# A change to a kernel

A Trainium2 kernel in Tile. Each change is traced through the code before it is run; then its result is given, and at the end why.

## The inputs

From the reference program:

~~~python
D_MODEL = 1024
BATCH = 1
SEQ = 2048
DEPTH = 1
CHUNK = 64
D_MIX = 2 * D_MODEL
SSD_WIDTH = D_MIX // 2
SSD_HEAD_DIM = 64
SSD_HEADS = SSD_WIDTH // SSD_HEAD_DIM
SSD_GROUPS = 2
SSD_STATE = 128
SSD_CONV = 4
SSD_XBC = SSD_WIDTH + 2 * SSD_GROUPS * SSD_STATE
ML_WIDTH = D_MIX - SSD_WIDTH
ML_HEADS = 8
ML_HEAD_DIM = ML_WIDTH // ML_HEADS
ML_CONV = 4
IN_COLS = (SSD_WIDTH + SSD_XBC + SSD_HEADS) + (4 * ML_WIDTH + 2 * ML_HEADS)
MOE_GROUPS = 4
EXPERTS_PER_GROUP = 8
N_EXPERTS = MOE_GROUPS * EXPERTS_PER_GROUP
TOP_K = 2
D_EXPERT = D_MODEL // 2
EPS = 1e-6
STAB_INIT = -1e30
kernel_name = "hybrid_ssd_mlstm_hiermoe_block"
_drawn_inputs = setup_inputs
def setup_inputs(seed: int = 0) -> dict:
    key = jax.random.key(seed)
    ks = jax.random.split(key, 26)
    nrm = lambda k, s, sc: jax.random.normal(k, s, jnp.float32) * sc
    dt0 = jnp.exp(jax.random.uniform(ks[6], (DEPTH, SSD_HEADS), jnp.float32, math.log(1e-3), math.log(1e-1)))
    return {
        "x": jax.random.normal(ks[0], (BATCH, SEQ, D_MODEL), jnp.float32),
        "norm1_w": 1.0 + nrm(ks[1], (DEPTH, D_MODEL), 0.02),
        "w_in": nrm(ks[2], (DEPTH, D_MODEL, IN_COLS), D_MODEL ** -0.5),
        "ssd_conv_w": nrm(ks[3], (DEPTH, SSD_CONV, SSD_XBC), SSD_CONV ** -0.5),
        "ssd_conv_b": nrm(ks[4], (DEPTH, SSD_XBC), 0.02),
        "ssd_dt_bias": dt0 + jnp.log(-jnp.expm1(-dt0)),
        "ssd_a_log": jnp.log(jax.random.uniform(ks[5], (DEPTH, SSD_HEADS), jnp.float32, 1.0, 16.0)),
        "ssd_d": 1.0 + nrm(ks[7], (DEPTH, SSD_HEADS), 0.1),
        "ssd_norm_w": 1.0 + nrm(ks[8], (DEPTH, SSD_WIDTH), 0.02),
        "ml_conv_w": nrm(ks[9], (DEPTH, ML_CONV, 2 * ML_WIDTH), ML_CONV ** -0.5),
        "ml_conv_b": nrm(ks[10], (DEPTH, 2 * ML_WIDTH), 0.02),
        "ml_i_bias": nrm(ks[11], (DEPTH, ML_HEADS), 0.1),
        "ml_f_bias": 3.0 + 3.0 * jax.random.uniform(ks[12], (DEPTH, ML_HEADS), jnp.float32),
        "ml_norm_w": 1.0 + nrm(ks[13], (DEPTH, ML_WIDTH), 0.02),
        "w_out": nrm(ks[14], (DEPTH, D_MIX, D_MODEL), D_MIX ** -0.5),
        "norm2_w": 1.0 + nrm(ks[15], (DEPTH, D_MODEL), 0.02),
        "router_g_w": nrm(ks[16], (DEPTH, D_MODEL, MOE_GROUPS), D_MODEL ** -0.5),
        "router_g_b": nrm(ks[17], (DEPTH, MOE_GROUPS), 0.01),
        "router_e_w": nrm(ks[18], (DEPTH, D_MODEL, N_EXPERTS), D_MODEL ** -0.5),
        "router_e_b": nrm(ks[19], (DEPTH, N_EXPERTS), 0.01),
        "exp_w_gate": nrm(ks[20], (DEPTH, N_EXPERTS, D_MODEL, D_EXPERT), D_MODEL ** -0.5),
        "exp_w_up": nrm(ks[21], (DEPTH, N_EXPERTS, D_MODEL, D_EXPERT), D_MODEL ** -0.5),
        "exp_w_down": nrm(ks[22], (DEPTH, N_EXPERTS, D_EXPERT, D_MODEL), D_EXPERT ** -0.5),
        "norm_f_w": 1.0 + nrm(ks[23], (D_MODEL,), 0.02),
    }
def setup_inputs(seed=0):
    import zlib
    import numpy as np
    out = dict(_drawn_inputs(seed))
    spreads = {}
    factors = {'ssd_norm_w': 10.332,
     'ml_conv_b': 4.011,
     'ml_i_bias': 64.0,
     'ml_norm_w': 16.059,
     'router_g_b': 28.155,
     'router_e_b': 19.045,
     'norm_f_w': 8.469,
     'norm2_w': 4.923}
    for name, (base, spread) in spreads.items():
        noise = np.random.default_rng([zlib.crc32(name.encode()), seed]).standard_normal(out[name].shape)
        drawn = base * np.exp(spread * noise) if base else spread * noise
        out[name] = __import__('jax').numpy.asarray(drawn.astype(out[name].dtype))
    for name, factor in factors.items():
        out[name] = (out[name] * factor).astype(out[name].dtype)
    return out
~~~

## The kernel

This version passes the check below. Parts that the changes do not touch are left out, as marked.

~~~python
from contextlib import ExitStack
from itertools import chain, islice
import concourse.bass as bass
import concourse.tile as tile
from concourse import mybir
from concourse._compat import with_exitstack
F32 = mybir.dt.float32
F32R = mybir.dt.float32r
I32 = mybir.dt.int32
U32 = mybir.dt.uint32
AF = mybir.ActivationFunctionType
OP = mybir.AluOpType
PSUM = bass.MemoryType.PSUM
DRAM = bass.MemoryType.DRAM
D = 1024
S = 2048
T = 512
NB = S // T
L = 128
NC = T // L
KD = D // 128
SH = 16
MH = 8
NE = 32
ASIDE = (4, 5, 6, 7, 24, 25, 26, 27)
NG = 4
NL = NE + NG
GE = NE // NG
FE = 512
EPS = 1e-6
NEG = -1e30
Z0, X0, B0, DT0, Q0, K0, V0, O0, I0 = 0, 1024, 2048, 2560, 2576, 3600, 4624, 5648, 6672
# ... lines 33 to 41 stand in the diff
def bc(ap, shape):
    return ap.to_broadcast(shape)
@with_exitstack
def hybrid_block_kernel(ctx, tc, x, norm1_w, w_in, ssd_conv_w, ssd_conv_b, ssd_dt_bias, ssd_a_log,
                        ssd_d, ssd_norm_w, ml_conv_w, ml_conv_b, ml_i_bias, ml_f_bias, ml_norm_w,
                        w_out, norm2_w, router_g_w, router_g_b, router_e_w, router_e_b,
                        exp_w_gate, exp_w_up, exp_w_down, norm_f_w, out, nblk=NB, dbg=None):
    nc = tc.nc
    V, A, G, PE = nc.vector, nc.scalar, nc.gpsimd, nc.tensor
    dbg = dbg or {}
    consts = ctx.enter_context(tc.tile_pool(name="consts", bufs=1))
    dram = ctx.enter_context(tc.tile_pool(name="dram", bufs=1, space=DRAM))
    x1d = dram.tile([S, D], F32, name="x1d")
    accd = dram.tile([S, D], F32, name="accd")
    rx, mx = ExitStack(), ExitStack()
    rt = rx.enter_context(tc.tile_pool(name="rt", bufs=1, side="right"))
    ps_s = ctx.enter_context(tc.tile_pool(name="ps_s", bufs=2, space=PSUM))
    ps_y = ctx.enter_context(tc.tile_pool(name="ps_y", bufs=2, space=PSUM))
    pers = mx.enter_context(tc.tile_pool(name="pers", bufs=1))
    hp = mx.enter_context(tc.tile_pool(name="hp", bufs=2))
    ring = mx.enter_context(tc.tile_pool(name="ring", bufs=6))
    blk = mx.enter_context(tc.tile_pool(name="blk", bufs=1))
    gcol = mx.enter_context(tc.tile_pool(name="gcol", bufs=2))
    wp = mx.enter_context(tc.tile_pool(name="wp", bufs=2))
    tmp = mx.enter_context(tc.tile_pool(name="tmp", bufs=2))
    ps_acc = mx.enter_context(tc.tile_pool(name="ps_acc", bufs=4, space=PSUM))
    def sc(shape, name):
        return ps_s.tile(shape, F32, name=name, tag="sc")
    def x_load(b):
        xt = []
        for i in range(4):
            if i % 2 == 0:
                xi = ring.tile([128, 2, D], F32, name="xi", tag="ring")
            nc.sync.dma_start(xi[:, i % 2, :], x[b * T + i * 128:b * T + i * 128 + 128, :])
            xt.append(xi[:, i % 2, :])
        return xt
    x0 = x_load(0)
    it = tmp.tile([128, 128], I32, name="it", tag="ta")
    G.iota(it, pattern=[[1, 128]], base=0, channel_multiplier=-1)
    ident = consts.tile([128, 128], F32, name="ident")
    V.tensor_scalar(ident, it, 0.0, None, op0=OP.is_equal)
    tri = pers.tile([128, 128], F32, name="tri")
    V.tensor_scalar(tri, it, 0.0, None, op0=OP.is_ge)
    neg = pers.tile([128, 128], F32, name="neg")
    V.tensor_scalar(neg, tri, 1.0, -NEG, op0=OP.subtract, op1=OP.mult)
    ones = consts.tile([128, 128], F32, name="ones")
    V.memset(ones, 1.0)
    selA = pers.tile([128, 24], F32R, name="selA")
    V.tensor_tensor(selA[:, 0:16], ident[:, 0:16], ident[:, 32:48], op=OP.add)
    V.tensor_tensor(selA[:, 16:24], ident[:, 64:72], ident[:, 96:104], op=OP.add)
    selB = pers.tile([128, 8], F32R, name="selB")
    V.tensor_tensor(selB, ident[:, 0:8], ident[:, 32:40], op=OP.add)
    tris = consts.tile([128, 128], F32, name="tris")
    V.tensor_scalar(tris, it, 0.0, None, op0=OP.is_gt)
    eio = consts.tile([128, NE], F32, name="eio")
    G.iota(eio, pattern=[[1, NE]], base=0, channel_multiplier=0, allow_small_or_imprecise_dtypes=True)
    gio = consts.tile([128, NE], F32, name="gio")
    G.iota(gio, pattern=[[1, NG], [0, NE // NG]], base=0, channel_multiplier=0,
           allow_small_or_imprecise_dtypes=True)
    tio = consts.tile([128, S // 128], F32, name="tio")
    G.iota(tio, pattern=[[128, S // 128]], base=0, channel_multiplier=1, allow_small_or_imprecise_dtypes=True)
    lst = dram.tile([NL * S, 8], I32, name="lst")
    ohs = consts.tile([128, NL], F32, name="ohs")
    V.memset(ohs, 0.0)
    eti = consts.tile([128, 2, NE], I32, name="eti")
    etf = consts.tile([128, 2, 3, NE], F32, name="etf")
    enz = consts.tile([128, 4, 3, 8], I32, name="enz")
    slz = consts.tile([128, 4, 3], I32, name="slz")
    cnt = consts.tile([1, 2 * NL + 2], I32, name="cnt")
    pcol = consts.tile([128, 172], F32, name="pcol")
    gb = pers.tile([128, 32], F32, name="gb")
    coef = pers.tile([128, 24], F32, name="coef")
    dco = pers.tile([128, SH], F32, name="dco")
    wg = pers.tile([128, KD, 64], F32R, name="wg")
    selg = pers.tile([64, 32], F32, name="selg")
    V.tensor_tensor(selg, ident[0:64, 0:32], ident[0:64, 32:64], op=OP.add)
    wr = consts.tile([128, KD, 36], F32, name="wr")
    rb = consts.tile([128, 36], F32, name="rb")
    CW_S, CW_M, CB_S, CB_M, N1, NS, NM, N2 = 0, 48, 112, 124, 140, 148, 156, 164
    if True:
        rows = tmp.tile([128, 2, 128], F32, name="rows", tag="th", bufs=3)
        V.memset(rows, 0.0)
        def prow(at, src, n):
            r, j = at % 124, at // 124
            G.dma_start(rows[r:r + n, j, :], src)
# ... lines 127 to 150 left out
        wgr = tmp.tile([128, KD, 32], F32, name="wgr", tag="cacc")
# ... lines 152 to 154 left out
        for k in range(KD):
# ... lines 156 to 163 left out
        for k in range(KD):
            V.tensor_scalar(wr[:, k, :], wr[:, k, :], pcol[:, N2 + k:N2 + k + 1], None, op0=OP.mult)
    def rsqrt_steps(pool, o, v, n, pool_engine=False):
# ... lines 167 to 171 left out
        for i in range(3):
            if pool_engine:
                G.tensor_tensor(t, r, r, op=OP.mult)
                G.tensor_tensor(t, t, v, op=OP.mult)
                G.tensor_scalar(t, t, -0.5, 1.5, op0=OP.mult, op1=OP.add)
                G.tensor_tensor(o, t, r, op=OP.mult)
# ... lines 178 to 190 left out
    G.memset(hist, 0.0)
    st = pers.tile([128, 2, T], F32, name="st")
    G.memset(st, 0.0)
    cst = pers.tile([128, MH, 129], F32, name="cst")
    G.memset(cst, 0.0)
# ... lines 196 to 211 left out
    def wpieces(w, r0, nk, c0, scale=None):
        for kp in range(nk // 2):
            raw = wp.tile([128, 2, T], F32, name="raw", tag="raw")
            a = r0 + kp * 256
            loads.append(nc.sync.dma_start(raw, w[a:a + 256, c0:c0 + T].rearrange("(k p) c -> p k c", p=128)))
# ... lines 217 to 224 left out
    def product(kind, w, r0, nk, c0, src, scale=None, side=iter(())):
        acc = accs()
        ps = wpieces(w, r0, nk, c0, scale)
        for k0 in range(0, nk, 2):
            two = [next(ps), next(ps)]
            for i in range(4):
                s = slice(i * 128, i * 128 + 128)
                for k, whi, wlo in two:
# ... lines 233 to 243 left out
    def conv(ps, ct, dest):
# ... lines 245 to 247 left out
        G.tensor_copy(raw[:, 0:3], hist[:, ct, :])
        A.copy(raw[:, 3:], ps)
        h = G.tensor_copy(hist[:, ct, :], raw[:, T:T + 3])
# ... lines 251 to 257 left out
        if aside:
            A.activation(t, raw[:, 0:T], AF.Identity, scale=w[0])
            G.tensor_tensor(a, a, t, op=OP.add)
# ... lines 261 to 273 left out
    def h_prep(xt, hs):
# ... lines 275 to 277 left out
        two = [[hp.tile([128, 4, T], F32R, name=n, tag=n) for n in ("hh", "hl")] for q in range(2)]
        hs += [[t[:, k % 4, :] for t in two[k // 4]] for k in range(KD)]
# ... lines 280 to 284 left out
        V.tensor_scalar(sst, sst, 1.0 / D, EPS, op0=OP.mult, op1=OP.add)
        rsqrt(gcol, rst, sst, 4)
        for i in range(4):
# ... lines 288 to 291 left out
            for q in range(2):
# ... lines 293 to 296 left out
                hh, hl = (a[:, :, i * 128:i * 128 + 128] for a in two[q])
                split(hh, hl, tp)
                yield
    def gates1(hs, to):
        gp = ps_y.tile([64, T], F32, name="gp", tag="py")
        for k in range(KD):
            for n in range(2):
                PE.matmul(gp, wg[:, k, :], hs[k][n], start=k + n == 0, stop=k + n == KD)
# ... lines 305 to 319 left out
        A.activation(sy, sy, AF.Exp, scale=-1.0)
# ... lines 321 to 419 left out
    def route(b, r, alloc=None):
# ... lines 421 to 425 left out
        V.tensor_scalar(sq, sq, 1.0 / D, EPS, op0=OP.mult, op1=OP.add)
# ... lines 427 to 491 left out
        if alloc:
# ... lines 493 to 496 left out
            for t in range(2):
# ... lines 498 to 500 left out
                V.tensor_tensor(eti[:, t], etf[:, t, 0], pe[:, t, 0], op=OP.add)
# ... lines 502 to 508 left out
        G.memset(en, 0)
# ... lines 510 to 531 left out
    def enlist(en, sl, i, n):
        d = G.indirect_dma_start(out=lst, out_offset=bass.IndirectOffsetOnAxis(ap=sl[:, i, n:n + 1], axis=0),
# ... lines 534 to 537 left out
        scat.append(d)
# ... lines 539 to 543 left out
    def scaled(x1, alloc):
        for n in range(2):
            n2 = alloc([128, T], F32, name="n2", tag="cacc")
            nc.sync.dma_start(n2, norm2_w[:, n * T:n * T + T].to_broadcast([128, T]))
            for i in range(4):
                xh = x1[:, i, n * T:n * T + T]
                G.tensor_tensor(xh, xh, n2, op=OP.mult)
                yield
    def routed(b, x1, rs):
        yield from route_half(1, x1, rs, tmp.tile)
        _, en, sl = route(b, rs)
        todo.extend((en, sl, i, n) for i in range(4) for n in range(3))
# ... lines 556 to 560 left out
    def moe(x1, x1s, rs):
        me = ExitStack()
        wr_ = me.enter_context(tc.tile_pool(name="m_raw", bufs=RAW, reuse_waits="tile"))
        wk = me.enter_context(tc.tile_pool(name="m_w", bufs=WK, reuse_waits="tile"))
        pa = me.enter_context(tc.tile_pool(name="m_pa", bufs=4, space=PSUM, reuse_waits="tile"))
        seq = list(range(NE))
        lows = []
        def piece(raw):
# ... lines 569 to 572 left out
            if len(lows) < FIRST:
                lows.append(low)
# ... lines 575 to 577 left out
        def load(w, e, r, c):
            raw = wr_.tile([128, 2, T], F32, name="mraw", tag="mraw")
            w = w[e] if isinstance(e, int) else w[bass.ds(e, 1)].rearrange("o r c -> (o r) c")
            loads.append(nc.sync.dma_start(raw, w[r:r + 256, c:c + T].rearrange("(k p) c -> p k c", p=128)))
            return raw
        def up_loads(e):
            for kp in range(KD // 2):
# ... lines 585 to 594 left out
        def stream():
            yield from up_loads(seq[0])
            for i, e in enumerate(seq):
                if i == NE - 2:
                    yield from down_loads(e)
                    yield from up_loads(seq[i + 1])
                    continue
                if i + 1 < NE:
                    yield from up_loads(seq[i + 1])
                yield from down_loads(e)
        ahead, raws, rest = [], [], stream()
        def begin(n):
            raws.extend(islice(rest, n))
        def feed(n):
            n = max(n, 0)
            begin(max(n - len(raws), 0))
            ahead.extend(map(piece, raws[:n]))
# ... lines 612 to 617 left out
        xgs = [me.enter_context(tc.tile_pool(name="m_g%d" % t, bufs=1, reuse_waits="tile")).tile([128, D], F32, name="xg%d" % t)
               for t in range(2)]
        for t in xgs:
            G.memset(t, 0.0)
        with tc.tile_pool(name="m_r", bufs=2, side="right", reuse_waits="tile") as mr:
            whole(route_half(1, x1, rs, mr.tile))
            whole(stores(x1d, S - T, x1s))
# ... lines 625 to 627 left out
            G.iota(rs["rank"], pattern=[[1, 2 * 128]], base=0, channel_multiplier=0,
# ... lines 629 to 633 left out
        mp = me.enter_context(tc.tile_pool(name="m_x", bufs=2, reuse_waits="tile"))
        nf = mp.tile([128, D], F32, name="nf", bufs=1)
        nc.sync.dma_start(nf, norm_f_w.to_broadcast([128, D]))
        pvs = [mp.tile([128, D], F32, name="pv%d" % t, bufs=1) for t in range(2)]
        fs = [mp.tile([128, D], F32, name="f%d" % t, bufs=1) for t in range(2)]
        pas = [[pa.tile([128, T], F32, name="%s%d" % (n, t), bufs=1) for n in ("pg", "pu")] for t in range(2)]
        pys = [ps_y.tile([128, T], F32, name="pyd%d" % t, tag="py") for t in range(2)]
        def gather(dst, src, at):
            return G.indirect_dma_start(out=dst, out_offset=None, in_=src,
                                        in_offset=bass.IndirectOffsetOnAxis(ap=at, axis=0),
                                        bounds_check=S - 1, oob_is_err=False)
        def pair(n, name):
            return [mp.tile([128, n, 128], F32R, name=name + p) for p in "hl"]
# ... lines 647 to 653 left out
        def turn(dst, src):
            for q in range(dst[0].shape[1] // 4):
                turn_split(dst, q, turned(src, q))
        def entry(at):
            en = mp.tile([128, 8], I32, name="en", bufs=10)
            after(nc.sync.dma_start(en, lst[at, :]), scat)
            return en[:, 0:1], en.bitcast(F32)[:, 3:4], en.bitcast(F32)[:, 4:5]
        def passes(p, x, k, w, first, last):
            for n, (a, ww) in enumerate(((x[0], w[0]), (x[1], w[0]), (x[0], w[1]))):
                PE.matmul(p, a[:, k, :], ww, start=first and n == 0, stop=last and n == 2)
        def up(t, x, w, k0):
            for i, ww in enumerate(w):
                k = k0 + i // 2
                passes(pas[t][i % 2], x, k, ww, k == 0, k == KD - 1)
        def both(p, x, k, w, first, last):
            one = [(p, x[0][:, k, :], w[0]), (p[0:64], x[0][:, k, 0:64], w[1])]
            for n, (o, a, ww) in enumerate(one[::-1] if last else one):
                PE.matmul(o, a, ww, start=first and n == 0, stop=last and n == 1)
        def up_half(x, w, k0):
            for i, ww in enumerate(w):
                k = k0 + i // 2
                both(pas[1][i % 2], x, k, ww, k == 0, k == KD - 1)
        def act_half(h, en, eng):
            rs, gr = en[1][0:64], en[2][0:64]
            u = mp.tile([64, T], F32, name="u", bufs=1)
            pg, pu = pas[1]
            A.copy(h[0:64], pg[64:128])
            A.activation(u, pu[64:128], AF.Copy, scale=gr)
            V.tensor_tensor(h[0:64], pg[0:64], h[0:64], op=OP.add)
            V.scalar_tensor_tensor(u, pu[0:64], gr, u, op0=OP.mult, op1=OP.add)
            A.activation(h[0:64], h[0:64], AF.Silu, scale=rs)
            eng.tensor_tensor(h[0:64], u, h[0:64], op=OP.mult)
        def turn_half(dst, src, n):
            p = sc([128, n, 64], "mt")
            for k in range(n):
                PE.transpose(p[:, k, :], src[0:64, k * 128:k * 128 + 128], ident[0:64, 0:64])
            split(dst[0][:, :, 0:64], dst[0][:, :, 64:128], p)
        def down_half(h, w, n, g=None):
            for f, ww in enumerate(w):
                both(pys[n], h, f, ww, f == 0, f == 3)
            pv = pvs[1][0:64, n * T:n * T + T]
            A.copy(pv, pys[n][64:128])
            if g is not None:
                V.tensor_tensor(pv, pv, g[0:64, n * T:n * T + T], op=OP.add)
            V.tensor_tensor(pv, pys[n][0:64], pv, op=OP.add)
        def act(t, h, en):
            A.activation(h, pas[t][0], AF.Silu, scale=en[1])
            V.scalar_tensor_tensor(h, pas[t][1], en[2], h, op0=OP.mult, op1=OP.mult)
        def down(t, h, w, n, g=None):
            for f, ww in enumerate(w):
                passes(pys[n], h, f, ww, f == 0, f == 3)
            pv = pvs[t][:, n * T:n * T + T]
            if g is not None:
                V.tensor_tensor(pv, pys[n], g[:, n * T:n * T + T], op=OP.add)
            elif n == 0:
                A.copy(pv, pys[n])
            else:
                V.tensor_copy(pv, pys[n])
        def square(f, sq):
            o = mp.tile([128, D], F32, name="o", bufs=1)
            A.activation(o, f, AF.Square, accum_out=sq)
        def norm(r, sq, pool_engine=True):
            n = sq.shape[1]
            v = mp.tile([128, n], F32, name="v%d" % n)
            V.tensor_scalar(v, sq, 1.0 / D, EPS, op0=OP.mult, op1=OP.add)
            whole(rsqrt_steps(mp, r, v, n, pool_engine))
        def add(t, en):
            return G.indirect_dma_start(out=accd, out_offset=bass.IndirectOffsetOnAxis(ap=en[0], axis=0),
                                        in_=pvs[t], in_offset=None, bounds_check=S - 1, oob_is_err=False,
                                        compute_op=OP.add)
        puts, ends = [], []
        def apart(d, ds):
            for o in ds:
                tc.declare_no_dep(d.ins, o.ins, reason="rows of other tokens")
        def puti(i, t):
            d = add(t, ens[i][t])
            apart(d, [o for j, o in puts if j == i or j // GE != i // GE])
            apart(d, [o for j, o in ends if j != i // GE])
            puts.append((i, d))
        def pull_up():
            u = pull(4)
            return [p[k] for i in range(0, 4, 2) for k in range(2) for p in u[i:i + 2]]
        def pull_down():
            return [p for u in pull(2) for p in u]
        order = ExitStack()
        order.enter_context(tc.manual_schedule())
        ens, ns, xs, hs, ht = {}, {}, {}, {}, {}
        def entries(i):
            e = seq[i]
# ... lines 743 to 752 stand in the diff
        d = fetch(0)
        for n, f in enumerate(lows[:4]):
            low = f()
            if n > 1:
                after(low, [d])
        xs[0] = [pair(KD, "x") for t in range(2)]
        turn(xs[0][0], xgs[0])
        sq = mp.tile([128, 2], F32, name="sq", bufs=1)
        V.memset(sq, 1.0)
        A.activation(sq, sq, AF.Silu)
        for f in lows[4:]:
            f()
        feed(START - FIRST)
        n = len(loads)
        begin(RAW)
        after(loads[n], [d])
        entries(0)
        fetch1(0)
        entries(1)
        with tc.If(ns[0] > 2):
            with tc.If(ns[0] < 4) as c:
                turn_half(xs[0][1], xgs[1], KD)
            with c.Else():
                turn(xs[0][1], xgs[1])
        fetch(1)
        V.memset(sq, 1.0)
        for t in pvs[1:] + fs:
            G.memset(t, 0.0)
        r = mp.tile([128, 2], F32, name="r", bufs=1)
        fen = {}
        def group_rows(g, q):
            for t in range(2):
                fen[t] = mp.tile([128, 8], I32, name="fen%d" % t, bufs=2)
                at = (NE + g) * S + (2 * q + t) * 128
                after(nc.sync.dma_start(fen[t], lst[at:at + 128, :]), scat)
            with tc.If(ngs[g] > 2 * q):
                for t in range(2):
                    d = gather(fs[t], accd, fen[t][:, 0:1])
                    apart(d, [o for j, o in puts if j // GE != g])
                    ends.append((g, d))
        def group_norm(g, q):
            with tc.If(ngs[g] > 2 * q):
                for t in range(2):
                    square(fs[t], sq[:, t:t + 1])
                norm(r, sq)
        def scale_rows(o, f, r):
            V.scalar_tensor_tensor(o, f, r, nf, op0=OP.mult, op1=OP.mult)
        def to_out(f, at):
            return G.indirect_dma_start(out=out, out_offset=bass.IndirectOffsetOnAxis(ap=at, axis=0),
                                        in_=f, in_offset=None, bounds_check=S - 1, oob_is_err=False)
        def group_out(g, q):
            with tc.If(ngs[g] > 2 * q):
                for t in range(2):
                    scale_rows(fs[t], fs[t], r[:, t:t + 1])
                    d = to_out(fs[t], fen[t][:, 0:1])
                    apart(d, outs)
                    outs.append(d)
        outs, ngs = [], {}
        def group(i):
            return (i - 2) // GE - 1, (i - 2) % GE
        def group_count(i):
            g, q = group(i)
            if q == 0:
                ngs[g] = nc.values_load(cnt[0:1, NL + NE + g:NL + NE + g + 1], engines=ENGS, min_val=0,
                                        max_val=S // 128)
            group_rows(g, q)
        gl, NW = NG - 1, 2 * NQ - 2
        sql, rl = (mp.tile([128, 2 * NQ], F32, name=n, bufs=1) for n in ("sql", "rl"))
        enl = mp.tile([128, 2 * NQ, 8], I32, name="enl", bufs=1)
        fl, gt = [], []
        def last_entries():
            at = (NE + gl) * S
            after(nc.sync.dma_start(enl, lst[at:at + 2 * NQ * 128, :].rearrange("(t p) w -> p t w", p=128)), scat)
        def last_gather(dst, at):
            d = gather(dst, accd, at)
            apart(d, [o for j, o in puts if j // GE != gl])
        def last_rows():
            for t in range(2):
                fl.append(fs[t])
                last_gather(fl[t], enl[:, t, 0:1])
        def last_rows2():
            assert next(rest, None) is None
            for t in range(2, 2 * NQ - 2):
                fl.append(wr_.tile([128, D], F32, name="mraw", tag="mraw"))
                last_gather(fl[t], enl[:, t, 0:1])
            for t in range(2):
                gt.append(xgs[t])
                last_gather(gt[t], ens[NE - 1][t][0])
        def last_squares(*ts):
            for t in ts:
                square(fl[t], sql[:, t:t + 1])
                if t < NW:
                    (V if t < 4 else G).tensor_tensor(fl[t], fl[t], nf, op=OP.mult)
        def last_norm():
            n = len(fl)
            norm(rl[:, 0:n], sql[:, 0:n], False)
        def last_out(ts):
            for t in ts:
                if t < NW:
                    A.activation(fl[t], fl[t], AF.Copy, scale=rl[:, t:t + 1])
                else:
                    scale_rows(fl[t], fl[t], rl[:, t:t + 1])
                d = to_out(fl[t], enl[:, t, 0:1])
                apart(d, outs)
                outs.append(d)
        def last_more():
            n = 2 * NQ - 2
            ng = nc.values_load(cnt[0:1, NL + NE + gl:NL + NE + gl + 1], engines=ENGS, min_val=0, max_val=S // 128)
            with tc.If(ng > n):
                for t in range(2):
                    last_gather(fs[t], enl[:, n + t, 0:1])
                    square(fs[t], sql[:, n + t:n + t + 1])
                norm(r, sql[:, n:n + 2], False)
                for t in range(2):
                    scale_rows(fs[t], fs[t], r[:, t:t + 1])
                    d = to_out(fs[t], enl[:, n + t, 0:1])
                    apart(d, outs)
                    outs.append(d)
        def second(f):
            with tc.If(ns[NE - 1] > 2):
                f(1)
        def expert_out():
            def out_rows(t):
                scale_rows(gt[t], pvs[t], r[:, t:t + 1])
                d = to_out(gt[t], ens[NE - 1][t][0])
                apart(d, outs)
                outs.append(d)
            norm(r, sq, False)
            out_rows(0)
            second(out_rows)
        def parts(i):
            j = i - 1
            late, cur = i > 0, i < NE
            if i + 1 < NE:
                xs[i + 1] = [pair(KD, "x") for t in range(2)]
            w, wd = [], []
            fin = 0 <= group(i)[0] < NG - 1 and group(i)[1] < NQ
            rows = (lambda t: gt[t]) if j == NE - 1 else lambda t: None
            def whole_or_half(k, full, half):
                with tc.If(ns[k] > 2):
                    with tc.If(ns[k] < 4) as c:
                        half()
                    with c.Else():
                        full()
            def upper(t, q):
                if t == 0:
                    w[:] = pull_up()
# ... lines 900 to 912 stand in the diff
            ps = []
            def split_x():
                for q, p in enumerate(ps):
                    turn_split(xs[i + 1][0], q, p)
            def downer(n):
                wd.extend(pull_down())
                down(0, ht[j][0], wd[4 * n:], n, rows(0))
            def down_second():
                def full():
                    for n in range(2):
                        down(1, ht[j][1], wd[4 * n:4 * n + 4], n, rows(1))
                def half():
                    for n in range(2):
                        down_half(ht[j][1], wd[4 * n:4 * n + 4], n, rows(1))
                whole_or_half(j, full, half)
            def put1():
                with tc.If(ns[j] > 2):
                    puti(j, 1)
            return dict(
                E=(i + 2 < NE, lambda: entries(i + 2)), F=(i + 2 < NE, lambda: fetch(i + 2)),
# ... lines 933 to 940 stand in the diff
                P=(late, lambda: puti(j, 0)), Q=(late, put1), r=(fin, lambda: group_count(i)),
                s=(fin, lambda: group_norm(*group(i))), m=(fin, lambda: group_out(*group(i))), z=(1 < i < 6, lambda: enlist(en, sl, i - 2, 2)), t=(True, last_rows), u=(True, last_rows2),
                y=(True, lambda: last_squares(0, 1)), k=(True, lambda: last_squares(2)),
                p=(True, lambda: last_squares(3)), l=(True, lambda: last_squares(4, 5)),
                j=(True, lambda: square(pvs[0], sq[:, 0:1])),
                f=(True, last_norm), v=(True, lambda: last_out((0, 1))), w=(True, lambda: last_out((2, 3))),
                x=(True, lambda: last_out((4, 5))), o=(True, last_more), q=(True, expert_out))
        held = 0
        for i in range(NE):
            acts = parts(i)
            if i == NE - 2:
                last_entries()
            if i == NE - 1:
                end = parts(NE)
            for c in ORDER if 0 < i < NE - 1 else LAST if i else HEAD:
                if c == ".":
                    feed(min(1, WK - len(ahead) - held))
                    continue
                if c == "h":
                    acts["H"], acts = end["H"], dict(end, D=acts["D"], b=acts["b"])
                    c = "H"
                if c == "+":
                    second(lambda t: square(pvs[t], sq[:, t:t + 1]))
                    continue
# ... lines 965 to 971 stand in the diff
            for i in range(4):
                for n in range(2):
                    enlist(en, sl, i, n)
            for t in range(2):
                G.indirect_dma_start(out=accd, out_offset=bass.IndirectOffsetOnAxis(ap=ens[NE - 1][t][0], axis=0),
                                     in_=pvs[t], in_offset=None, bounds_check=S - 1, oob_is_err=False)
            for e in range(NE):
                nt = nc.values_load(cnt[0:1, NL + e:NL + e + 1], min_val=0, max_val=S // 128)
                with tc.If(nt > 2):
                    wu = list(up_pieces(e))
                    wu = [p[k] for i in range(0, KD, 2) for k in range(2) for p in wu[i:i + 2]]
                    wd = [p for u in down_pieces(e) for p in u]
                    with tc.For_i(2, nt, 1) as t:
                        at = entry(bass.ds(t * 128 + e * S, 128))
                        gather(xgs[0], x1d, at[0])
                        x, h, hp = pair(KD, "x"), mp.tile([128, T], F32, name="h"), pair(4, "h")
                        turn(x, xgs[0])
                        up(0, x, wu, 0)
                        act(0, h, at)
                        turn(hp, h)
                        for n in range(2):
                            down(0, hp, wd[4 * n:4 * n + 4], n)
                        add(0, at)
            with tc.For_i(0, S // 128, 1) as t:
                nc.sync.dma_start(fs[0], accd[bass.ds(t * 128, 128), :])
                square(fs[0], sq[:, 0:1])
                norm(r, sq)
                scale_rows(fs[0], fs[0], r[:, 0:1])
                nc.sync.dma_start(out[bass.ds(t * 128, 128), :], fs[0])
        me.close()
    hs = []
    whole(h_prep(x0, hs))
    g1, gate, side, store = [], [], iter(()), iter(())
    whole(gates1(hs, g1))
    whole(gates2(*g1, gate))
    for b in range(nblk):
        t0 = b * T
        dt, cum, eacs, etot, dec, vs, enm = gate
        def hsrc(k, hs=hs):
            return hs[k]
        acc = product("c", w_in, 0, KD, B0, hsrc, N1, side)
        whole(side)
        bn, ct, cbm = [], [], []
        bt = []
        for j in range(4):
            g = j % 2
            if j < 2:
                t = tmp.tile([128, T], F32, name="bt", tag="m", bufs=3)
                bt.append(t)
            else:
                t = blk.tile([128, T], F32, name="ct%d" % g)
                ct.append(t)
            conv(acc[j], 8 + j, t)
        def bc_turn():
            for g in range(2):
                p = sc([128, NC, 128], "tb")
                for c in range(NC):
                    PE.transpose(p[:, c, :], bt[g][:, c * L:c * L + L], ident)
                t = blk.tile([128, NC, 128], F32, name="bn%d" % g)
                A.copy(t, p)
                bn.append(t)
                yield
                p = sc([128, NC, L], "cb")
                for c in range(NC):
                    s = slice(c * L, c * L + L)
                    PE.matmul(p[:, c, :], bt[g][:, s], ct[g][:, s], start=True, stop=True)
                t = blk.tile([128, NC, L], F32, name="cbm%d" % g)
                V.tensor_tensor(t, p, bc(tri[:, None, :], [128, NC, L]), op=OP.mult)
                cbm.append(t)
                yield
        def ssd_x(g, side=iter(())):
            acc = product("c", w_in, 0, KD, X0 + g * T, hsrc, N1, side)
            whole(side)
            xs = ring.tile([128, NC, T], F32, name="xs", tag="ring")
            for j in range(4):
                xc = tmp.tile([128, T], F32, name="xc", tag="m", bufs=3)
                conv(acc[j], 4 * g + j, xc)
                p = sc([128, NC, 128], "tx")
                for c in range(NC):
                    PE.transpose(p[:, c, :], xc[:, c * L:c * L + L], ident)
                A.copy(xs[:, :, j * 128:j * 128 + 128], p)
            return xs
# ... lines 1054 to 1057 left out
        def ssd_scan(g, xs):
            hg = slice(8 * g, 8 * g + 8)
            for half in range(2):
                py = [ps_y.tile([128, T], F32, name="py", tag="py") for _ in range(2)]
                xd = []
                for ci in range(2):
                    c = 2 * half + ci
                    t = tmp.tile([128, T], F32, name="xd", tag="ta")
                    G.tensor_tensor(v64(t), v64(xs[:, c, :]), h64(dt[:, c, hg]), op=OP.mult)
                    xd.append(t)
                for q in range(4):
                    ar = sc([128, 2, 2, L], "ar")
                    sg = tmp.tile([128, 2, 2, L], F32, name="sg", tag="sg")
                    for j in range(2):
                        h = 8 * g + 2 * q + j
                        PE.matmul(ar[:, j], bc(selA[:, h:h + 1], [128, 128]),
                                  br1[:, half * 256:half * 256 + 256], start=True, stop=True)
                        for ci in range(2):
                            c = 2 * half + ci
# ... lines 1077 to 1080 left out
                    V.tensor_tensor(m.rearrange("p j c l -> p j (c l)"), sg.rearrange("p j c l -> p j (c l)"),
                                    bc(cbm[g][:, 2 * half:2 * half + 2].rearrange("p c l -> p (c l)")[:, None, :],
# ... lines 1083 to 1087 left out
                for ci in range(2):
                    c = 2 * half + ci
                    xe = tmp.tile([128, T], F32, name="xe", tag="tb")
                    G.tensor_tensor(v64(xe), v64(xd[ci]), h64(dec[:, c, hg]), op=OP.mult)
# ... lines 1092 to 1100 left out
                    G.tensor_tensor(v64(xs[:, c, :]), v64(xs[:, c, :]), h64(dco[:, hg]), op=OP.mult)
                    G.tensor_tensor(xs[:, c, :], xs[:, c, :], y, op=OP.add)
# ... lines 1103 to 1115 left out
        x1 = rt.tile([128, 4, D], F32, name="x1")
# ... lines 1117 to 1122 left out
        def ssd_gate(g, xs):
            acc = product("t", w_in, 0, KD, Z0 + g * T, hsrc, N1)
            sy2 = gcol.tile([128, 4], F32, name="sy2")
            for i in range(4):
# ... lines 1127 to 1130 left out
                V.tensor_tensor(xs[:, i, :], xs[:, i, :], z, op=OP.mult)
                A.activation(t, xs[:, i, :], AF.Square, accum_out=sy2[:, i:i + 1])
# ... lines 1133 to 1135 left out
            for i in range(4):
                V.tensor_scalar(xs[:, i, :], xs[:, i, :], ry[:, i:i + 1], None, op0=OP.mult)
        def ssd_turn(g, xs, m):
            return transposed(lambda c, j: xs[:, c, j * 128:j * 128 + 128], NS + 4 * g, m)
        def ml_qk(c0, ct0, u, side=iter(())):
            dst = ring.tile([128, 4, T], F32, name="qk", tag="ring")
            acc = product("c", w_in, 0, KD, c0 + u * T, hsrc, N1, side)
# ... lines 1143 to 1146 left out
        def ml_v(u):
            v = ring.tile([128, NC, 4, 129], F32, name="v", tag="ring")
            G.memset(v[:, :, :, 128:129], 1.0)
            acc = product("t", w_in, 0, KD, V0 + u * T, hsrc, N1)
# ... lines 1151 to 1214 left out
        def ml_gate(u, v, side=iter(())):
            acc = product("t", w_in, 0, KD, O0 + u * T, hsrc, N1, side)
# ... lines 1217 to 1224 left out
        if b == 0:
            pad = tmp.tile([128, 32, 8], I32, name="pad", tag="th", bufs=3)
            G.memset(pad, 0)
            G.memset(pad[:, :, 0:1], S)
            scat.append(G.dma_start(lst.rearrange("(p a b) w -> p a (b w)", p=128, b=32),
                        bc(pad.rearrange("p b w -> p (b w)")[:, None, :], [128, NL * S // 128 // 32, 256])))
        hs, g1, gate, m0, m1, rs = [], [], [], [], [], {}
# ... lines 1232 to 1255 left out
        if more:
            side = chain(h_prep(xt, hs), side, gates1(hs, g1))
# ... lines 1258 to 1267 left out
        if not more:
            x1s = [ring.tile([128, 2, D], F32, name="x1s", tag="ring") for i in range(2)]
# ... lines 1270 to 1282 left out
        if more:
            store = chain(store, scaled(x1, tmp.tile), stores(x1d, t0, x1))
# ... lines 1285 to 1296 left out
def kernel(**inputs):
# ... lines 1298 to 1302 left out
    for name in _INS:
# ... lines 1304 to 1307 left out
        args.append(nc.dram_tensor(f"in_{name}_dram", a.shape, mybir.dt.from_np(a.dtype), kind="ExternalInput").ap())
    args.append(nc.dram_tensor("out_0_dram", (S, D), F32, kind="ExternalOutput").ap())
# ... lines 1310 to 1312 left out
    return _np.asarray(r.results[0]["out_0_dram"]).reshape(1, S, D)
~~~

## The check

Each version is built for the chip and then run in the instruction-level simulator with its race detector on. The run must end, and the outputs must be finite and agree with the reference within bounds. A version can fail by a data race, a semaphore race, a deadlock, NaN or inf, wrong values, a read of memory that it has not written, or a refusal by the build. The simulator fills memory that was never written with NaN and refuses most reads of bytes that still belong to an earlier tile. Tile gives a tile its slot at its first write; tiles of one tag take their slots in the order in which the code first writes them, while other ready work may be reordered; a deadlock over slots is found when the kernel is built.

## Change 1, to the kernel above

~~~diff
--- before.py
+++ after.py
@@ -33,9 +33,9 @@
 KSCALE = 128 ** -0.5
 RAW, WK = 6, 14
 ENGS = (mybir.EngineType.PE, mybir.EngineType.Activation, mybir.EngineType.DVE, mybir.EngineType.Pool)
-ORDER = '.A.EB.HKC..r.Xa..D.b.dYePFzsg..Qm'
-HEAD = 'AEB......TCaS.r...D.bdYeF'
-LAST = 'HKd.e.PgQ..tA..B..C....uayDhkbpdKlejfgv+owxq'
+ORDER = '.A.E.H.cG.r.Xa...nbPFzs...Qm'
+HEAD = 'AEB......TCaS.r...D.bGF'
+LAST = 'HKd.Ze.PgQ..tA..B..C....uayDhkbpdKlejfgv+owxq'
 NQ = 4
 FIRST, START = 6, 8
 WB = 5
@@ -743,10 +743,7 @@
             ens[i] = [(eti[:, t, e:e + 1], etf[:, t, 1, e:e + 1], etf[:, t, 2, e:e + 1]) for t in range(2)]
             ns[i] = nc.values_load(cnt[0:1, seq[i]:seq[i] + 1], engines=ENGS, min_val=0, max_val=S // 64)
         def fetch(i):
-            d = gather(xgs[0], x1d, eti[:, 0, seq[i]:seq[i] + 1])
-            if i:
-                fetch1(i)
-            return d
+            return gather(xgs[0], x1d, eti[:, 0, seq[i]:seq[i] + 1])
         def fetch1(i):
             with tc.If(ns[i] > 2):
                 gather(xgs[1], x1d, ens[i][1][0])
@@ -900,13 +897,56 @@
                     up(0, xs[i][0], w, q)
                 else:
                     whole_or_half(i, lambda: up(1, xs[i][1], w, q), lambda: up_half(xs[i][1], w, q))
+            def branch(k, two, one):
+                with tc.If(ns[k] > 2) as c2:
+                    with tc.If(ns[k] < 4) as c:
+                        two(True)
+                    with c.Else():
+                        two(False)
+                with c2.Else():
+                    one()
+            def uppers():
+                w2 = pull_up()
+                def one():
+                    up(0, xs[i][0], w2, KD // 2)
+                def two(half):
+                    if half:
+                        turn_half(xs[i][1], xgs[1], KD)
+                    else:
+                        turn(xs[i][1], xgs[1])
+                    one()
+                    for q, ww in ((0, w), (KD // 2, w2)):
+                        if half:
+                            up_half(xs[i][1], ww, q)
+                        else:
+                            up(1, xs[i][1], ww, q)
+                branch(i, two, one)
+            def downers():
+                wd.extend(pull_down())
+                wd.extend(pull_down())
+                def one():
+                    for n in range(2):
+                        down(0, ht[j][0], wd[4 * n:4 * n + 4], n)
+                def two(half):
+                    if half:
+                        turn_half(ht[j][1], hs[j][1], 4)
+                    else:
+                        turn(ht[j][1], hs[j][1])
+                    one()
+                    for n in range(2):
+                        if half:
+                            down_half(ht[j][1], wd[4 * n:4 * n + 4], n)
+                        else:
+                            down(1, ht[j][1], wd[4 * n:4 * n + 4], n)
+                branch(j, two, one)
             def act1():
+                hs[i].append(mp.tile([128, T], F32, name="h"))
                 whole_or_half(i, lambda: act(1, hs[i][1], ens[i][1]), lambda: act_half(hs[i][1], ens[i][1], V if i == NE - 1 else G))
             def turn_h():
                 ht[j] = [pair(4, "h") for t in range(2)]
                 turn(ht[j][0], hs[j][0])
             def act0():
-                hs[i] = [mp.tile([128, T], F32, name="h") for t in range(2)]
+                hs[i] = [mp.tile([128, T], F32, name="h")]
                 act(0, hs[i][0], ens[i][0])
             def turn_x():
                 turn(xs[i + 1][0], xgs[0])
@@ -933,8 +973,9 @@
                 A=(cur, lambda: upper(0, 0)), B=(cur, lambda: upper(1, 0)), C=(cur, lambda: upper(0, KD // 2)),
                 D=(cur, lambda: upper(1, KD // 2)), b=(cur, act1), a=(cur, act0), X=(i + 1 < NE, turn_x),
                 T=(True, lambda: ps.extend(turned(xgs[0], q) for q in range(2))), S=(True, split_x),
-                Y=(i + 1 < NE, lambda: whole_or_half(i + 1, lambda: turn(xs[i + 1][1], xgs[1]),
-                                                     lambda: turn_half(xs[i + 1][1], xgs[1], KD))),
+                Z=(cur, lambda: whole_or_half(i, lambda: turn(xs[i][1], xgs[1]),
+                                              lambda: turn_half(xs[i][1], xgs[1], KD))),
+                c=(cur, uppers), n=(late, downers), G=(i + 1 < NE, lambda: fetch1(i + 1)),
                 H=(late, turn_h), K=(late, lambda: whole_or_half(j, lambda: turn(ht[j][1], hs[j][1]),
                                                                lambda: turn_half(ht[j][1], hs[j][1], 4))),
                 d=(late, lambda: downer(0)), e=(late, lambda: downer(1)), g=(late, down_second),
@@ -965,7 +1006,7 @@
                 ok, f = acts[c]
                 if ok:
                     f()
-                    held += {"A": 4, "C": 4, "d": 2, "e": 2, "B": -4, "D": -4, "g": -4}.get(c, 0)
+                    held += {"A": 4, "c": -4, "C": 4, "d": 2, "e": 2, "B": -4, "D": -4, "g": -4}.get(c, 0)
         order.close()
         more_flag = nc.values_load(cnt[0:1, 2 * NL + 1:2 * NL + 2], min_val=0, max_val=S // 128 + 2 * NQ)
         with tc.If(more_flag > 2 * NQ):
~~~

### Trace

1. The diff, in order.
 - `ORDER`, `HEAD`, `LAST`: in `ORDER`, `B`, `K`, `C`, `D`, `d`, `e`, `g` and `Y` give way to `c`, `G`, `n`. `HEAD` drops `d`, `Y`, `e` and gains `G`. `LAST` gains `Z`.
 - `fetch`: no longer calls `fetch1`, so `xgs[1]` is filled only by `fetch1(0)` and by `G`.
 - `branch`, `uppers`, `downers`: a three-way If over `ns`, touching `xs[i][1]`, `ht[j][1]`, `pas`, `pys`, `pvs`, the `sc` PSUM tiles and the `m_w` pieces.
 - `act0`, `act1`: the second `h` tile is created in `act1`.
 - dict: `Y` removed; `Z`, `c`, `n`, `G` added.
 - `held`: `"c": -4` added.

2. Do the order strings and the dict agree? No string still contains `Y`. `c`, `n` and `G` appear in `ORDER`, `G` in `HEAD`, `Z` in `LAST`, and all are keys. In `LAST`, after `h`, `acts` becomes `dict(end, D=..., b=...)`. The letters that follow (`k b p d K l e j f g v o w x q`) are all keys, and `+` is handled apart. No KeyError.

3. Are the weight pieces taken in the order `stream` gives? The stream is up0, up1, down0, up2, down1, ..., up30, down29, down30, up31, down31. `HEAD` pulls 4 at `A` and 4 at `C` (up0). `ORDER` at i=1 pulls 4 at `A`, 4 at `c` (up1), then 2+2 at `n` (down0). At i=30 it takes up30 and down29. `LAST` takes `d`, `e` (down30), `A`, `C` (up31), `d`, `e` (down31). The orders match. In `uppers`, `w` is still what `upper(0, 0)` stored, and `w2` is a separate list. In `downers`, `wd` holds 8 entries sliced `4 * n:4 * n + 4`; `down` iterates its whole argument, so both slices have four.

4. Can the 14 piece slots run out, or the loads fall short of `assert next(rest, None) is None`? With 8 pieces ready (START), `HEAD` runs: A leaves 4 with held 4; B gives held 0; six dots give 10; C leaves 6 with held 4; four dots give 10; D; one dot gives 11.
 At i=1: dot 12; A 8, held 4; dots 9 and 10; the dot after `H` has room 14-10-4=0; `c` leaves 6, held 4-4=0; dots 7, 8, then 11; `n` leaves 7; three dots give 10.
 A middle trip starting at 10: 11; A 7; 8, 9, 10; `c` 6; 7, 8, 11; `n` 7; 10. That is 12 fed and 12 used.
 The old string also ends each trip at 10 (11, 7, 8, 9, C 5, 8, 10, 12, 8, 10). `LAST` therefore starts from the same 10 and has the same dots, so the exhausted-stream assertion sees the same count. During `c` live pieces are at most 4+10=14. `pull` is left out, but demand fits.

5. Who fills `xgs[1]`, and before which read? `fetch1(0)` fills it, and the printed If turns it into `xs[0][1]`. `G` in `HEAD` runs `fetch1(1)`; `c` at i=1 reads it through `turn(xs[i][1], xgs[1])`; the `G` right after `c` runs `fetch1(2)`. At i=30 `G` runs `fetch1(31)`, read by `Z` in `LAST`, ahead of `B`. The later overwrite by `last_rows2` (`u`) comes after `Z`. `ens[i+1]` and `ns[i+1]` exist, since `entries(i + 2)` ran one trip earlier and `entries(1)` ran before the loop. The rows are guarded by `ns > 2` on both sides, and `G.memset(t, 0.0)` covers the rest.
 For `xgs[0]`, `fetch(1)` is read at `T`; `F` then gathers expert 2 for `X` at i=1. The single-buffer order is unchanged.

6. Could `xs` lack a slot? `pair` uses names `xh`, `xl` in a pool with `bufs=2`, so two pairs are live. At `c` in trip i, `xs[i][0]` holds one slot and `xs[i][1]` takes the other at its first write. After `c` both have had their last read, then `X` writes `xs[i+1][0]`. In `HEAD` both slots hold `xs[0]`; `S` follows `C`, the last read of `xs[0][0]`, and `D` finishes `xs[0][1]` before trip 1's `c`. In `LAST`, `xs[31][0]` comes from `X` at i=30, and `Z` takes the free slot. The write order 0,1,0,1 is kept.

7. Is the delayed read of `hs[j][1]` endangered by `act0`? Tag `h` has two slots. `H` turns `hs[j][0]`; `a` writes `hs[i][0]` into that slot; `n` reads `hs[j][1]`; only then does `b` append and write `hs[i][1]`. Had `b` preceded `n`, a third live tile would be needed; it does not. In `LAST`, `H` and `K` consume `hs[30]` before `a`, and `b` precedes the second `K`, so `hs[31][1]` exists when read. `ht` behaves the same way: `H` writes `ht[j][0]` after the previous `n` ended both old pairs.

8. Are PSUM groups kept whole across the branches? `pas[0]` starts at `A` (k=0) outside the If, and exactly one branch adds k=4..7 and stops. `pas[1]` runs k=0..7 in one branch, then `b` drains it. The transposes in `two` write `sc` tiles; two live PSUM tiles do not share a bank, so their `first_mm` clears, which the Trainium skill (PSUM) confines to one bank and the written quadrants, miss `pas`. Does a stop in an earlier-traced branch spoil the next? Old `D` had the same form for `pas[1]`, and the three branches exclude each other at run time; in this kernel `first_mm` alone resets bits.

9. `pys[n]` is written by `down(0)`, drained to `pvs[0]`, then restarted by the second tile; Tile orders the drain before the restart. `P` adds `pvs[0]` after `n`, and `Q` adds `pvs[1]` under the same `ns[j] > 2` that wrote it. The `apart` lists are untouched and `puts` still grows in the order P, Q. In the half case only partitions 0:64 of `hs` are written, and `turn_half` reads `src[0:64, ...]`.

10. Is `branch` well formed? `c.Else()` follows its If inside `c2`, and `c2.Else()` directly follows the closing of `c2`. New tile lifetimes sit wholly inside the nested Ifs, as the `sc` tiles' already did. How releases in sibling branches are emitted is not printed; no printed line shows a conflict.

11. Forecast: no fault survives. The riskiest new access is `n` reading `hs[j][1]` after `act0` has taken a slot of the same tag; it is closed by `act1` doing `hs[i].append(...)` only at `b`, after `n`. The remaining doubt is the builder's handling of the three-way If. A pass is expected.

Verdict before the run: it passes the check (chance of passing: 82 in 100).

### Result

The version passed the check. It also gave the right result on a Trainium2 chip.

## Why change 1 passed

A near version deadlocked:

~~~text
DeadlockException: Deadlock detected!
Tile mraw_19251 (needed by I-19252, InstDMACopy from kernel.py::581) is waiting for a slot of tag 'mraw' (without tag= or offset=, a tile's tag is its name) of pool 'm_raw' (bufs=6); all of that tag's slots are held by mraw_19061, mraw_19067, mraw_19073, mraw_19225, mraw_19231, mraw_19237.
Tile h_19047 (needed by I-19050, BassTileConditionalBlock from kernel.py::889) is waiting for a slot of tag 'h' (without tag= or offset=, a tile's tag is its name) of pool 'm_x' (bufs=2); all of that tag's slots are held by h_18670, h_19046.
If the tiles on a line above must be live at the same time, raise bufs= for their tag or give some of them another tag.
[cut]
~~~

From that version to this one:

~~~diff
--- before.py
+++ after.py
@@ -34,5 +34,5 @@
 RAW, WK = 6, 14
 ENGS = (mybir.EngineType.PE, mybir.EngineType.Activation, mybir.EngineType.DVE, mybir.EngineType.Pool)
-ORDER = '.A.E.H.cG.r.Xab...nPFzs...Qm'
+ORDER = '.A.E.H.cG.r.Xa...nbPFzs...Qm'
 HEAD = 'AEB......TCaS.r...D.bGF'
 LAST = 'HKd.Ze.PgQ..tA..B..C....uayDhkbpdKlejfgv+owxq'
@@ -941,4 +941,5 @@
                 branch(j, two, one)
             def act1():
+                hs[i].append(mp.tile([128, T], F32, name="h"))
                 whole_or_half(i, lambda: act(1, hs[i][1], ens[i][1]), lambda: act_half(hs[i][1], ens[i][1], V if i == NE - 1 else G))
             def turn_h():
@@ -946,5 +947,5 @@
                 turn(ht[j][0], hs[j][0])
             def act0():
-                hs[i] = [mp.tile([128, T], F32, name="h") for t in range(2)]
+                hs[i] = [mp.tile([128, T], F32, name="h")]
                 act(0, hs[i][0], ens[i][0])
             def turn_x():
~~~

The easiest place to break is tag `h`, which the message gives as two slots in pool `m_x`. `downers` now delays the read of `hs[j][1]` to `n`, while `a` puts `hs[i][0]` in the slot that `turn_h` has freed at `H`. Both slots are then held, so `hs[i][1]` can be written only after `n`. The line that keeps this is `ORDER`, with `...nbP`: the two-tile branch of `n` reads `hs[j][1]`, then `b` writes the new tile.

The near version had `Xab...n`. Its message shows `h_19047`, needed by a conditional block, waiting while `h_18670` and `h_19046` hold both slots. Likely these are `hs[i][1]` at `b`, `hs[j][1]` and `hs[i][0]`. `b` waited for a slot that only the later `n` would release, and the scheduled order put `n` behind `b`. The full `mraw` line likely follows: pieces and pulls behind `b` could not drain the six raw slots.

The rule is stated under the check: a slot is given at the first write, in code order, and a slot deadlock is found at build. By it, moving the second `mp.tile` from `act0` to `act1` should not decide the case alone; either edit alone was not run.

The trace in hindsight. Step 7 decided it: it found that `b` before `n` would need "a third live tile" and that `n` comes first. The near version's message confirms that counterfactual. The piece counts of step 4 (11 after `HEAD`, 10 after each `ORDER` trip, at most 14 live) recount correctly.

Step 1 is false in "`xgs[1]` is filled only by `fetch1(0)` and by `G`": `G.memset(t, 0.0)` and `last_rows2` also write it, as step 5 says itself.

Step 10 is too broad in "New tile lifetimes sit wholly inside the nested Ifs": that holds for `xs[i][1]` and `ht[j][1]` in an `ORDER` trip, but `hs[i][1]` is written under the If of `b` and read under that of the next trip's `n`, and in `LAST` `xs[31][1]` lives from `Z` to `D`. The pass settles step 10's doubt about how the builder handles the three-way If. Step 4 rested in part on `pull`, whose lines are left out. Step 11 names the `append` "only at `b`, after `n`"; by the slot rule it is the order of `n` and `b`, not the place of the `mp.tile` call, that closes the risk.

To carry over. When a change delays the last read of a tile in a two-slot tag, list the first writes and last reads of that tag in schedule order, and check that the third tile's first write comes after the delayed read.
